# A change to a kernel

A Trainium2 kernel in raw Bass. Each change is traced through the code before it is run; then its result is given, and at the end why.

## The inputs

From the reference program:

~~~python
D_MODEL = 1024
BATCH = 1
SEQ = 128
DEPTH = 2
DEC_BATCH = 1
DEC_SEQ = 512
PAST_LEN = 128
GRID_W = 64
HEAD_DIM = 64
NA_HEADS = 4
NA_WIN_ROWS = 8
NA_WIN_COLS = 16
NA_QCOLS = 16
NA_KCOLS = 32
POOL_GROUPS = 4
POOL_GW = 64
POOL_WINDOWS = (2, 4, 8, 16)
MLA_HEADS = 4
MLA_Q_RANK = 256
MLA_KV_RANK = 128
MLA_NOPE = 64
MLA_ROPE = 32
MLA_V = 64
SWA_HEADS = 4
SWA_KV_HEADS = 2
SWA_WINDOW = 128
SWA_BLOCK = 128
D_FF = 4 * D_MODEL
Q_BLOCK = 128
ROPE_THETA = 10000.0
EPS = 1e-6
NEG = -1e30
IN_SIZES = (NA_HEADS * HEAD_DIM, NA_HEADS * HEAD_DIM, NA_HEADS * HEAD_DIM,
            POOL_GROUPS * POOL_GW,
            MLA_Q_RANK, MLA_KV_RANK, MLA_ROPE,
            SWA_HEADS * HEAD_DIM, SWA_KV_HEADS * HEAD_DIM, SWA_KV_HEADS * HEAD_DIM)
IN_COLS = sum(IN_SIZES)
MIX_WIDTH = NA_HEADS * HEAD_DIM + POOL_GROUPS * POOL_GW + MLA_HEADS * MLA_V + SWA_HEADS * HEAD_DIM
kernel_name = 'hybrid_dit_parallel_heads_step'
~~~

The reference program's inputs, by name, type and shape:

~~~text
x_prompt: float32 [1, 128, 1024]
x_sample: float32 [1, 512, 1024]
cache_na_k: float32 [1, 2, 128, 4, 64]
cache_na_v: float32 [1, 2, 128, 4, 64]
cache_mla_ckv: float32 [1, 2, 128, 128]
cache_mla_kpe: float32 [1, 2, 128, 32]
cache_swa_k: float32 [1, 2, 128, 2, 64]
cache_swa_v: float32 [1, 2, 128, 2, 64]
c: float32 [1, 1024]
c_ctx: float32 [1024]
norm1: float32 [2, 1024]
norm2: float32 [2, 1024]
w_ada: float32 [2, 1024, 6144]
b_ada: float32 [2, 6144]
w_in: float32 [2, 1024, 1952]
w_out: float32 [2, 1024, 1024]
na_q_norm: float32 [2, 64]
na_k_norm: float32 [2, 64]
na_rpb: float32 [2, 4, 15, 31]
pool_w: float32 [2, 4, 64, 64]
pool_scale: float32 [2, 256]
mla_q_a_norm: float32 [2, 256]
mla_w_uq: float32 [2, 256, 384]
mla_kv_norm: float32 [2, 128]
mla_w_ukv: float32 [2, 128, 512]
mla_q_norm: float32 [2, 96]
mla_k_norm: float32 [2, 96]
swa_q_norm: float32 [2, 64]
swa_k_norm: float32 [2, 64]
swa_sink: float32 [2, 4]
mlp_w1: float32 [2, 1024, 4096]
mlp_w2: float32 [2, 4096, 1024]
~~~

## The kernel

This version passes the check below. Parts that the changes do not touch are left out, as marked.

~~~python
from contextlib import ExitStack
import numpy as np
import concourse.bass as bass
from concourse import mybir
ALU = mybir.AluOpType
ACT = mybir.ActivationFunctionType
AX_X = mybir.AxisListType.X
F32 = mybir.dt.float32
F32R = mybir.dt.float32r
P = 128
D = 1024
KC = D // P
DEPTH = 2
CTX, LAT, PAST = 128, 512, 128
NTOK = CTX + LAT
NT = NTOK // P
# ... lines 17 to 22 left out
EPS = 1e-6
# ... lines 24 to 28 left out
KV_RANK, Q_RANK, NOPE, ROPE, DV = 128, 256, 64, 32, 64
QK = NOPE + ROPE
# ... lines 31 to 64 left out
GAINS = {"na_q_norm": 64, "na_k_norm": 64, "swa_q_norm": 64, "swa_k_norm": 64, "mla_q_a_norm": 256,
         "mla_q_norm": 96, "mla_k_norm": 96, "mla_kv_norm": 128, "swa_sink": 4}
GAIN_AT = dict(zip(GAINS, np.cumsum([0, *GAINS.values()])[:-1].tolist()))
NGAIN = sum(GAINS.values())
# ... lines 69 to 116 left out
        self.at = {s[:-1]: i for i, s in enumerate(steps)}
# ... lines 118 to 123 left out
    def __call__(self, ins, sem=None):
        sem = self.own if sem is None else sem
# ... lines 126 to 129 left out
def hybrid_kernel(nc, a, o):
# ... lines 131 to 137 left out
        before = sum(2 if p[1] == "C" else 1 for p in pairs[:i])
# ... lines 139 to 141 left out
    def at(name, off, shape, dt=F32):
        size = int(np.prod(shape[1:]))
        assert off + size <= room, (name, off + size, room)
        return nc.alloc_sbuf_tensor_at(name, shape, dt, offset=base + 4 * off)
# ... lines 146 to 164 left out
    gains = sb("gains", [P, NGAIN])
    cache_in = sb("cache_in", [P, 128 + 32 + 256 + 128])
    rope_d = sb("rope_d", [P, 2, 4, HD])
    rope_c = sb("rope_c", [P, 2, 4, ROPE])
# ... lines 169 to 185 left out
    A0 = top[0]
# ... lines 187 to 210 left out
    rstds = [at("rstd", A0 + 12192, [P, NTOK]), at("rstd_z", G0, [P, NTOK])]
    c_q = at("c_q", A0, [P, 4, NTOK])
    c_k = at("c_k", A0 + 2560, [P, 4, NTOK + PAST])
    c_v = at("c_v", A0 + 5632, [P, NT + 1, 256])
    T0 = A0 + 7168
    cq_st = at("cq_st", T0, [P, NT, Q_RANK])
    ckv_st = at("ckv_st", T0 + 8480, [P, NT, KV_RANK + ROPE])
    q_st = at("q_st", T0, [P, NT, 4 * QK])
    k_st = at("k_st", T0 + 2080, [P, NT + 1, 4, QK])
    cqT_hi = at("cqT_hi", T0 + 4384, [P, 2, NTOK], F32R)
    cqT_lo = at("cqT_lo", T0 + 5664, [P, 2, NTOK], F32R)
# ... lines 222 to 235 stand in the diff
    a_q = at("a_q", A0, [P, 2, NTOK])
    a_k = at("a_k", A0 + 2560, [P, 2, NTOK + PAST])
    a_v = at("a_v", A0 + 4096, [P, NCB, 2, 256])
    a_vx = at("a_vx", A0 + 6144, [P, 2, 256])
    a_bias = at("a_bias", A0 + 6656, [P, 8, 4, 48])
    d_q = at("d_q", A0 + 8192, [P, 2, NTOK])
    d_k = at("d_k", A0 + 10752, [P, NTOK + PAST])
    d_v = at("d_v", A0 + 11520, [P, NT + 1, P])
    T1 = A0 + 12288
# ... lines 245 to 259 left out
    with ctx:
# ... lines 261 to 263 left out
        def sem(name):
            return ctx.enter_context(nc.semaphore(name))
        x_in_dma, vec_dma, const_dma, gain_dma = sem("x_in_dma"), sem("vec_dma"), sem("const_dma"), sem("gain_dma")
        cache_dma, pool_w_dma = sem("cache_dma"), sem("pool_w_dma")
# ... lines 268 to 276 left out
        consts_set = sem("consts_set")
        pool_chain = sem("pool_chain")
# ... lines 279 to 284 stand in the diff
        w_hi_ready, p_read, t_act, m_act = sem("w_hi_ready"), sem("p_read"), sem("t_act"), sem("m_act")
        cond_exp, ada_rows, sq_ready, sqrt_ready = sem("cond_exp"), sem("ada_rows"), sem("sq_ready"), sem("sqrt_ready")
        h_hi_ready, st_sq, st_sqrt, t_hi = sem("h_hi_ready"), sem("st_sq"), sem("st_sqrt"), sem("t_hi")
# ... lines 288 to 295 left out
        h_lo_ready, st_mean, st_normed = sem("h_lo_ready"), sem("st_mean"), sem("st_normed")
# ... lines 297 to 390 left out
        def wait_unit_done(eng, n):
# ... lines 392 to 401 left out
            elif kind == "up":
                eng.wait_ge(p_done, proj_at[(l, "ukv", NT)] + 1)
            elif kind == "cq" and u[2] == 0:
                eng.wait_ge(cq_half, l + 1)
# ... lines 406 to 413 stand in the diff
            if n == "k":
                return k_st[:, :, :, :].rearrange("p t h w -> p (t h) w")
# ... lines 416 to 419 left out
        def sq_of(n):
            if n == "q":
                return sq_up[:, :].rearrange("p (g w) -> p g w", w=QK)
# ... lines 423 to 456 left out
        def wait_ada(eng, u):
            eng.wait_ge(ada_dma[ada_place(u)], 16 * (len(ada_before(u)) + 1))
# ... lines 459 to 487 stand in the diff
            return u // 48, 4 * ADA_GROUPS[k // 4] if k < 16 else k
        SEGMENTS = ((0, 0, CTX), (1, CTX, NTOK))
        def build_table(do, eng, b, sem):
# ... lines 491 to 493 left out
            mask = col_mask[:, {0: 0, 1: 1, 2: 1, 3: 2}[b], :].unsqueeze(1).unsqueeze(1)
            do(eng.tensor_tensor(a_table[b][:, :, :, :], bias, mask.broadcast_to([P, 4, 8, KCOLS]), ALU.add), sem)
        block = ctx.enter_context(nc.Block())
        @block.sync
        def _(sp):
# ... lines 499 to 558 left out
            sp.dma_start(rope_d[:, :, :, :], a["rope_d"]).then_inc(const_dma, 16)
            sp.dma_start(rope_c[:, :, :, :], a["rope_c"]).then_inc(const_dma, 16)
            sp.dma_start(band[:, :, :], a["band"]).then_inc(const_dma, 16)
            sp.dma_start(col_mask[:, :, :], a["col_mask"]).then_inc(const_dma, 16)
            for l in range(DEPTH):
                U = 45 * l
                if l:
                    sp.wait_ge(z_lo_ready, 2 * W1_PER_LAYER * l)
                    sp.wait_ge(st_normed, norm_at(l - 1, "swkv") + 1)
# ... lines 568 to 571 left out
                for k, name in enumerate(("mla_q_norm", "mla_k_norm")):
                    sp.dma_start(gcol[0:NOPE, k:k + 1], a[name][l, 0:NOPE].unsqueeze(1)).then_inc(gcol_dma, 16)
                for name, w in GAINS.items():
                    sp.dma_start(gains[:, GAIN_AT[name]:GAIN_AT[name] + w],
                                 a[name][l].unsqueeze(0).broadcast_to([P, w])).then_inc(gain_dma, 16)
                sp.dma_start(cache_in[:, 0:128], a["cache_mla_ckv"][0, l]).then_inc(cache_dma, 16)
                sp.dma_start(cache_in[:, 128:160], a["cache_mla_kpe"][0, l]).then_inc(cache_dma, 16)
                sp.dma_start(cache_in[:, 160:416], a["cache_na_k"][0, l].rearrange("t h d -> t (h d)")).then_inc(cache_dma, 16)
                sp.dma_start(cache_in[:, 416:544], a["cache_swa_k"][0, l].rearrange("t h d -> t (h d)")).then_inc(cache_dma, 16)
# ... lines 581 to 606 left out
                sp.wait_ge(st_normed, norm_at(l, "nak") + 1)
# ... lines 608 to 615 left out
                sp.wait_ge(st_mean, norm_at(l, "swkv") + 1)
                sp.dma_start(pool_band[:, :, :, :], a["pool_band"]).then_inc(band_dma, 16)
                sp.wait_ge(st_normed, norm_at(l, "swkv") + 1)
# ... lines 619 to 645 left out
        def _(pool):
# ... lines 647 to 661 left out
            def normalise(l, kinds):
                for pair in [p for kind in kinds for p in attention_pairs(kind)]:
                    i = pair_at[(l, *pair)]
                    pool.wait_ge(rinv_ready, i + 1)
# ... lines 666 to 672 stand in the diff
                pool.wait_ge(bias_scaled, l + 1)
                pool.wait_ge(p_done, proj_at[(l, "pool", NT - 1)] + 1)
# ... lines 675 to 680 left out
        def _(act):
# ... lines 682 to 687 left out
            def split_hi(n):
                if n >= len(units):
                    return
                act.wait_ge(w_dma[n % 2], dma_count(n))
                if n >= 2:
                    wait_unit_done(act, n - 2)
                w = unit_width(n)
                copy(w_hi[:, n % 2, 0:w], w_raw[:, n % 2, 0:w], w_hi_ready)
# ... lines 696 to 702 left out
            def ada_tick(first, k):
                unit = ada_ticks_of(first)[k][1]
# ... lines 705 to 710 left out
            def ada_ticks(first, ks):
                for k in ks:
                    ada_tick(first, k)
# ... lines 714 to 726 left out
            def first_norm(l):
                if l:
# ... lines 729 to 734 left out
                    split_hi(45 * l + 1)
                    take_rstd(l)
                    ada_ticks(48 * l, range(5, 10))
                else:
                    root_x(0)
                    ada_ticks(0, range(5))
# ... lines 741 to 752 stand in the diff
                if c % 2:
# ... lines 754 to 761 left out
            def h_halves(nrm, chunks=range(KC)):
                l, sh = nrm // 2, (SHIFT1, SHIFT2)[nrm % 2]
                for c in chunks:
                    act.wait_ge(acol_ready, 3 * l + 1 + c // 4)
                    act.wait_ge(mod_ready, 12 * l + 2 + 2 * (c // 4))
                    act.wait_ge(hf_ready, KC * l + c + 1)
                    if c in H_DVE:
                        for m, s, e in SEGMENTS:
                            do(nc.scalar.activation(h_hi[:, c, s:e], hf[:, c % 4, s:e], ACT.Identity,
                                                    bias=mod[:, l % 2, sh + c, m:m + 1]), h_hi_ready if m else None)
                    else:
                        for m, s, e in SEGMENTS:
                            do(nc.scalar.activation(hf[:, c % 4, s:e], hf[:, c % 4, s:e], ACT.Identity,
                                                    scale=acol[:, c, m:m + 1], bias=mod[:, l % 2, sh + c, m:m + 1]))
                        copy(h_hi[:, c, :], hf[:, c % 4, :], h_hi_ready)
            def load_exp():
                do(nc.scalar.activation(warm[:, :], cexp[:, 0:1], ACT.Exp))
            def evacuate(l, n, t, dst, src_cols):
# ... lines 780 to 782 left out
                if n == "ukv":
                    v = src.rearrange("p (h c) -> p h c", h=4)
                    s = kv_scale[:, t:t + 1] if t < NT else None
                    copy(k_st[:, t, :, 0:NOPE], v[:, :, 0:NOPE], scale=s)
                    copy(c_v[:, t, :].rearrange("p (h d) -> p h d", h=4), v[:, :, NOPE:NOPE + DV], p_read, scale=s)
                else:
                    copy(dst, src[:, 0:src_cols], p_read)
            def square(l, n):
# ... lines 791 to 801 stand in the diff
                do(nc.scalar.activation(out, x, ACT.Square), st_sq)
            def root(l, n):
                act.wait_ge(st_mean, norm_at(l, n) + 1)
                do(nc.scalar.activation(hstat[:, :], hstat[:, :], ACT.Sqrt), st_sqrt)
            def turn(l, n, part):
# ... lines 807 to 810 left out
                elif n == "ckv":
# ... lines 812 to 881 left out
            def row(ap, n):
                return ap.rearrange("(r c) -> r c", r=n)
            for l in range(DEPTH):
                for r, src, n in ((R_ADA, a["b_ada"][l], 48), (R_N1, a["norm1"][l], 8), (R_N2, a["norm2"][l], 8),
                                  (R_PS, a["pool_scale"][l], 2), (R_C, a["c_ctx"], 8), (R_C + 8, a["c"][0], 8),
                                  (R_QA, a["mla_q_a_norm"][l], 2), (R_KV, a["mla_kv_norm"][l], 1)):
                    act.dma_start(vec_in[r:r + n, l, :], row(src, n)).then_inc(vec_dma, 16)
# ... lines 889 to 899 left out
            for l in range(DEPTH):
                U = 45 * l
                late = 48 * l + 16
                first_norm(l)
                def unit(n, name, dst, cols, root_of=None, tiles=NT, split=True, first=0):
                    if split:
                        split_hi(U + n + 1)
                    for t in range(first, tiles):
                        evacuate(l, name, t, dst(t), cols)
                        if t == 1 and root_of:
                            root(l, root_of)
                unit(0, "cq", lambda t: cq_st[:, t, :], 256, split=False)
                ada_ticks(late, late_ticks(l, 1))
                turn(l, "cq", 0)
# ... lines 914 to 935 stand in the diff
                    unit(3, "naq", lambda t: st[:, 0, t, :], 256, first=first, tiles=tiles, split=False)
# ... lines 937 to 942 stand in the diff
                for h in range(4):
                    turn(l, "k", h)
# ... lines 945 to 949 left out
                attention(l, "C", {0: lambda: naq(2, 3), 2: lambda: naq(3, 4), 10: lambda: naq(4, NT),
                                   11: lambda: square(l, "naq"), 12: nak_begins})
                unit(4, "nak", lambda t: st[:, 1, t, :], 256, "naq", first=1)
# ... lines 953 to 1060 left out
        def _(dve):
# ... lines 1062 to 1095 left out
            def ada_ticks(first, ks):
                for k in ks:
                    ada_tick(first, k)
# ... lines 1099 to 1139 left out
            def low_halves(l, i, names):
                for name in names:
                    dve.wait_ge(x_hi_ready, 8 * (4 * l + i) + X_MADE.index(name) + 1)
                    do(V.tensor_tensor(x_of("lo", name)[:, i, :], x_of("raw", name)[:, i, :], f32(x_of("hi", name)[:, i, :]),
                                       ALU.subtract), x_lo_ready)
# ... lines 1145 to 1153 left out
            def h_of(l):
                nrm, sh, rstd = 2 * l, SHIFT1, rstds[0]
                dve.wait_ge(m_act, acc_ix.last_reader(acc_ix.at[(l, "rstd")])[1])
                def lo(c):
                    dve.wait_ge(h_hi_ready, KC * l + c + 1)
                    if c not in H_DVE:
                        do(V.tensor_tensor(h_lo[:, c, :], hf[:, c % 4, :], f32(h_hi[:, c, :]), ALU.subtract), h_lo_ready)
                        return
                    for m, s, e in SEGMENTS:
                        do(V.scalar_tensor_tensor(h_lo[:, c, s:e], hf[:, c % 4, s:e], mod[:, l % 2, sh + c, m:m + 1],
# ... lines 1164 to 1186 stand in the diff
            def norm(l, n):
# ... lines 1188 to 1194 stand in the diff
                do(V.tensor_reduce(hs, sq_of(n), AX_X, ALU.add))
                do(V.tensor_scalar(hstat[:, :], hstat[:, :], 1.0 / w, EPS, ALU.mult, ALU.add), st_mean)
                dve.wait_ge(st_sqrt, norm_at(l, n) + 1)
                do(V.reciprocal(hstat[:, :], hstat[:, :]))
                shape = list(x.shape)
                do(V.tensor_tensor(x, x, hs.unsqueeze(len(shape) - 1).broadcast_to(shape), ALU.mult))
                row = gains[:, GAIN_AT[gain]:GAIN_AT[gain] + w]
                for _ in shape[1:-1]:
                    row = row.unsqueeze(1)
# ... lines 1204 to 1213 left out
                cos, sin = [rope_d[:, k].unsqueeze(2).broadcast_to(list(x.shape)) for k in range(2)]
                do(V.tensor_tensor(tmp[0], x, cos, ALU.mult))
                swapped(tmp[1], x, sin)
                do(V.tensor_tensor(x, tmp[0], tmp[1], ALU.add), st_normed)
            def swapped(out, x, sin):
                w = x.shape[3] // 4
                for f in range(2):
# ... lines 1221 to 1244 stand in the diff
                do(V.scalar_tensor_tensor(kv_out[:, :], ckv_st[:, 0, 0:KV_RANK], kv_scale[:, 0:1], row, ALU.mult, ALU.mult),
                   st_normed)
            def take_ckv(l):
# ... lines 1248 to 1269 stand in the diff
                if first == 0:
                    row = gain_row("mla_q_norm").broadcast_to([P, 4, ROPE])
                    do(V.tensor_tensor(q_rope[:, 0], q[:, 0], row, ALU.mult))
                    first = 1
                x, out, sin = q[:, first:end], q_rope[:, first:end], q_rope_sin[:, first - 1:end - 1]
                cos_tab, sin_tab = [rope_q[:, k, first - 1:end - 1].unsqueeze(2).broadcast_to(list(x.shape)) for k in range(2)]
                do(V.tensor_tensor(out, x, cos_tab, ALU.mult))
# ... lines 1277 to 1283 stand in the diff
                do(V.scalar_tensor_tensor(each, each, 1.0 / QK, eps_q[:, 0:NT].unsqueeze(2).broadcast_to([P, NT, 4]),
                                          ALU.mult, ALU.add), st_mean)
                beside_root()
                dve.wait_ge(st_sqrt, norm_at(l, "q") + 1)
                do(V.reciprocal(hstat[:, :], hstat[:, :]))
                x = st_of("q")
                do(V.tensor_tensor(x[:, :, NOPE:QK], q_rope[:, :, :, :].rearrange("p t h w -> p (t h) w"),
                                   hs.unsqueeze(2).broadcast_to([P, 20, ROPE]), ALU.mult))
                dve.wait_ge(out_ckv, 32 * (l + 1))
# ... lines 1293 to 1305 stand in the diff
                i = trans_ix.at[(l, n, part)]
                dve.wait_ge(t_hi, 3 * l + {"cq": 0, "ckv": 2}[n] + part + 1)
# ... lines 1308 to 1316 left out
            def attention(l, kind_list):
# ... lines 1318 to 1323 left out
                def maxima(i, pair):
# ... lines 1325 to 1333 left out
                    if kind == "D" and b is not None:
                        lo = max(b - 1, 0)
# ... lines 1336 to 1375 left out
            def add_gated(d, gate, b, sem):
# ... lines 1377 to 1380 left out
                do(V.scalar_tensor_tensor(x, lat_part, gate[:, 1:2], x, ALU.mult, ALU.add), sem)
# ... lines 1382 to 1389 left out
            do(V.tensor_scalar(cexp[:, :], cexp[:, :], 1.0, None, ALU.add))
# ... lines 1391 to 1396 left out
            do(V.memset(hstat[:, :], 1.0))
            for l in range(DEPTH):
# ... lines 1399 to 1409 stand in the diff
                late = 48 * l + 16
                h_of(l)
                split_lo(U + 2)
                take_ckv(l)
# ... lines 1414 to 1436 stand in the diff
                split_lo(U + 5)
                split_lo(U + 6)
# ... lines 1439 to 1488 left out
                def take_plain(n, row):
                    dve.wait_ge(plain_done, 2 * PLAIN * l + 2 * units[n][3] + row + 1)
# ... lines 1491 to 1602 left out
        def _(pe):
# ... lines 1604 to 1657 left out
            def ada_tick(first, k):
                turned, unit = ada_ticks_of(first)[k]
# ... lines 1660 to 1667 left out
                if unit:
                    u = first + unit[1]
                    wait_ada(pe, u)
                    if u % 4 == 0 and u:
                        pe.wait_ge(ada_rows, u // 4 - (first % 48 != 32 and unit[1] >= 4))
# ... lines 1673 to 1683 left out
            def ada_ticks(first, ks):
                for k in ks:
                    ada_tick(first, k)
# ... lines 1687 to 1708 left out
            def first_norm(l):
                wait_read(trans_ix, did["t"] - 1, t_act, t_dve)
                wait_read(trans_ix, did["t"] - 2, t_act, t_dve)
                if l:
                    ada_ticks(48 * l, range(4))
                    begin_acc((l, "sum1"))
                    token_sums(l, 0)
                    token_sums(l, 1)
# ... lines 1717 to 1734 stand in the diff
            def project_cq(l, ks):
                if ks[0] == 0:
                    if did["p"]:
                        pe.wait_ge(p_read, did["p"])
                    wait_read(acc_ix, acc_ix.at[(l, "rstd")], m_act, m_dve)
                    if l:
                        wait_read(acc_ix, acc_ix.at[(l, "sum1")], m_act, m_dve)
                half = KC // 2
                for k in ks:
                    n = 45 * l + k // half
                    pe.wait_ge(w_lo_ready, splits(n))
                    w = [x[:, n % 2, 0:half * MLA_W].rearrange("p (k c) -> p k c", k=half) for x in (w_hi, w_lo)]
                    pe.wait_ge(h_lo_ready, l * KC + k + 1)
                    for t in range(NT):
                        tok = slice(P * t, P * t + P)
                        for q, (x, r) in enumerate(((h_hi, 0), (h_lo, 0), (h_hi, 1))):
                            last = M.matmul(bank(CQ_BANKS[t])[:, 0:MLA_W], x[:, k, tok], w[r][:, k % half, :],
                                            start=k == 0 and q == 0, stop=k == KC - 1 and q == 2)
                        if k == KC - 1:
                            last.then_inc(p_done, 1)
                            did["p"] += 1
                    if k == half - 1:
                        last.then_inc(cq_half, 1)
            def project(l, n, name, tiles=range(NT), half=None):
                s = n % 2
                pe.wait_ge(w_lo_ready, splits(n))
                for t in tiles:
                    i = proj_at[(l, name, t)]
                    assert i == did["p"]
                    if i >= 2:
                        pe.wait_ge(p_read, i - 1)
                    tok = slice(P * t, P * t + P)
                    if name == "uq":
                        w = [x[:, s, 0:768].rearrange("p (k c) -> p k c", k=2) for x in (w_hi, w_lo)]
                        x, cols, kk = (cqT_hi[:, :, tok], cqT_lo[:, :, tok]), 4 * QK, 2
                    elif name == "ukv":
                        w = [x[:, s, 768:1280].rearrange("p (k c) -> p k c", k=1) for x in (w_hi, w_lo)]
                        x = [y[:, tok].unsqueeze(1) for y in (ckvT_hi, ckvT_lo)]
                        cols, kk = 512, 1
                    else:
                        w = [x[:, s, 0:unit_width(n)].rearrange("p (k c) -> p k c", k=KC) for x in (w_hi, w_lo)]
                        x, cols, kk = (h_hi[:, :, tok], h_lo[:, :, tok]), unit_width(n) // KC, KC
                    for k in range(kk) if half is None else range(4 * half, 4 * half + 4):
                        for q, (p, r) in enumerate(((0, 0), (1, 0), (0, 1))):
                            last = M.matmul(bank(proj_bank(i))[:, 0:cols], x[p][:, k, :], w[r][:, k, :],
                                            start=k == 0 and q == 0, stop=k == kk - 1 and q == 2)
                    if half == 0:
                        continue
                    last.then_inc(p_done, 1)
                    did["p"] += 1
            def attention(l, kind_list, before_turn):
# ... lines 1786 to 1823 left out
                def turn(i, pair):
# ... lines 1825 to 1877 left out
            for l in range(DEPTH):
# ... lines 1879 to 1882 left out
                late = 48 * l + 16
                pe.wait_ge(p_read, proj_at[(l, "cq", 1)] + 1)
                pe.wait_ge(ckv_read, NT * l + 2)
# ... lines 1886 to 1888 left out
                pe.wait_ge(ckv_read, NT * (l + 1))
                for c in range(2):
                    transpose_step((l, "cq", c), [(cq_st[:, t, P * c:P * c + P], P * t) for t in range(NT)])
                ada_ticks(late, late_ticks(l, 2))
                pe.wait_ge(cache_dma, 64 * (l + 1))
                transpose_step((l, "ckv", 0), [(ckv_st[:, t, 0:P], P * t) for t in range(NT)]
                               + [(cache_in[:, 0:P], NTOK)])
                ada_ticks(late, late_ticks(l, 3))
                pe.wait_ge(t_dve, KC + 3 * l + 2)
# ... lines 1898 to 1905 stand in the diff
                    transpose_step((l, "k", h), [(k_st[:, t, h, :], P * t) for t in range(NT + 1)])
# ... lines 1907 to 1912 stand in the diff
                q_head(3)
                pe.wait_ge(st_normed, norm_at(l, "k") + 1)
# ... lines 1915 to 1917 left out
                project(l, U + 3, "naq", range(1, 2))
                quiet()
                def naq_half(t, half):
                    project(l, U + 3, "naq", range(t, t + 1), half)
# ... lines 1922 to 1937 left out
                pe.wait_ge(st_normed, norm_at(l, "naq") + 1)
# ... lines 1939 to 1941 left out
                pe.wait_ge(st_normed, norm_at(l, "nak") + 1)
# ... lines 1943 to 1948 left out
                pe.wait_ge(st_normed, norm_at(l, "swq") + 1)
# ... lines 1950 to 1952 left out
                pe.wait_ge(st_normed, norm_at(l, "swkv") + 1)
# ... lines 1954 to 2078 left out
                for row in range(2):
                    pe.wait_ge(z_scaled, 2 * w1_index(first) + row + 1)
# ... lines 2081 to 2108 left out
def constants():
# ... lines 2110 to 2112 left out
    for name, width in (("rope_d", HD), ("rope_c", ROPE)):
        quarter = width // 4
        freqs = (THETA ** (-np.arange(quarter, dtype=np.float32) / np.float32(quarter))).astype(np.float32)
        tab = np.zeros((2, LAT, 2, 2, quarter), np.float32)
# ... lines 2117 to 2133 left out
    for g, w in enumerate(POOL_WINDOWS):
        for side in range(2):
            o = np.arange(EDGE)[None, :] - REACH * side
            lo, hi = o - w // 2, o - w // 2 + w
            lo, hi = (lo, np.minimum(hi, P)) if side else (np.maximum(lo, 0), hi)
# ... lines 2139 to 2160 left out
~~~

## The check

Each version is built for the chip and then run in the instruction-level simulator with its race detector on. The run must end, and the outputs must be finite and agree with the reference within bounds. A version can fail by a data race, a semaphore race, a deadlock, NaN or inf, wrong values, a read of memory that it has not written, or a refusal by the build. The simulator fills memory that was never written with NaN and refuses most reads of bytes that still belong to an earlier tile.

## Change 1, to the kernel above

~~~diff
--- before.py
+++ after.py
@@ -222,14 +222,15 @@
     ckvT_hi = at("ckvT_hi", T0 + 6944, [P, NTOK + PAST], F32R)
     ckvT_lo = at("ckvT_lo", T0 + 7712, [P, NTOK + PAST], F32R)
     kv_out = at("kv_out", T0 + 9280, [P, KV_RANK])
-    sq_cq = at("sq_cq", T0 + 2080, [P, NT, Q_RANK])
-    sq_ckv = at("sq_ckv", T0 + 3360, [P, NT, KV_RANK + ROPE])
+    sq_cq = at("sq_cq", A0 + 5632, [P, NT, Q_RANK])
+    sq_ckv = at("sq_ckv", A0 + 4512, [P, NT, KV_RANK + ROPE])
     sq_up = at("sq_up", T0 + 4384, [P, NT * 4 * QK])
     sq_k = at("sq_k", T0 + 6304, [P, (NT + 1) * 4 * NOPE])
     R0 = A0 + 2560
     q_rope, q_rope_sin = at("q_rope", R0, [P, NT, 4, ROPE]), at("q_rope_sin", R0 + 640, [P, 4, 4, ROPE])
     rope_q, rope_k = at("rope_q", R0 + 1152, [P, 2, 4, ROPE]), at("rope_k", R0 + 1408, [P, 2, 4, ROPE])
     k_rope, kpe_stat = at("k_rope", R0 + 1664, [P, 2, 4, ROPE]), at("kpe_stat", R0 + 1920, [P, 8])
+    old_sq = at("old_sq", R0 + 2752, [P, ROPE])
     kv_scale, eps_q = at("kv_scale", R0 + 1928, [P, 8]), at("eps_q", R0 + 1936, [P, 8])
     pr_c = at("pr_c", T0, [P, 2, 2, NT * P])
     pt_c = at("pt_c", T0 + 2560, [P, 2, 2, NT * P])
@@ -279,6 +280,7 @@
         dv_ready = sem("dv_ready")
         t_done, p_done, m_done, y_done = sem("t_done"), sem("p_done"), sem("m_done"), sem("y_done")
         cq_half, ckv_read = sem("cq_half"), sem("ckv_read")
+        ckv_squared, cq_squared, k_placed = sem("ckv_squared"), sem("cq_squared"), sem("k_placed")
         ada_used, ada_turned = sem("ada_used"), sem("ada_turned")
         scored, turned, pv_done = sem("scored"), sem("turned"), sem("pv_done")
         act_chain = sem("act_chain")
@@ -406,8 +408,14 @@
             else:
                 eng.wait_ge(p_done, proj_at[(l, kind, NT - 1)] + 1)
         NORMS = ("ckv", "q", "k", "naq", "nak", "swq", "swkv")
+        def turned_halves(x, s):
+            return x.rearrange("p t (f s w) -> p t f s w", f=2, s=2)[:, :, :, s, :]
+        def gain_row(name):
+            return gains[:, GAIN_AT[name] + NOPE:GAIN_AT[name] + QK].unsqueeze(1)
         def norm_at(l, n):
             return l * len(NORMS) + NORMS.index(n)
+        def square_at(l, n):
+            return l * (len(NORMS) - 1) + NORMS.index(n) - 1
         def st_of(n):
             if n == "q":
                 return q_st[:, :, :].rearrange("p t (h w) -> p (t h) w", w=QK)
@@ -459,29 +467,26 @@
         IN_ATTENTION, EARLY = 20, 2
         LAG = {"C": 2, "AD": 3}
         def late_ticks(l, stage):
-            cuts = (0, 0, 2, 4, 6, 10, 18)
+            cuts = (0, 0, 2, 4, 7, 9, 14, 19, 20)
             return range(cuts[stage], cuts[stage + 1])
-        TWO_BANKS = [(("turn", (k - 5) // 4) if k >= 5 and k % 4 == 1 else None, ("unit", k) if k < 16 else None)
-                     for k in range(18)]
+        TWO_BANKS = [(None, ("unit", k)) for k in range(16)]
+        for q, k in ((3, 16), (2, 14), (1, 8), (0, 5)):
+            TWO_BANKS.insert(k, (("turn", q), None))
         ONE_BANK = [(("turn", k // 5), None) if k % 5 == 4 else (None, ("unit", k - k // 5)) for k in range(20)]
-        FIRST_TICKS = []
+        ROW_TICKS = [(None, ("unit", k)) for k in range(4)]
         for q in range(4):
-            FIRST_TICKS += [(None, ("unit", 4 * q + k)) for k in range(4)] + [(("turn", q), None)]
-        LATER_TICKS = [(None, ("unit", k)) for k in range(4)]
-        for q in range(4):
-            LATER_TICKS += [(None, ("unit", k)) for k in range(4 * q + 4, min(4 * q + 5, 16))] + [(("turn", q), None)]
-            LATER_TICKS += [(None, ("unit", k)) for k in range(4 * q + 5, min(4 * q + 8, 16))]
-        TURN_ENDS = ((0, 5, 10, 15, 20), (0, 6, 11, 16, 20))
-        def turn_slice(l, q):
-            ends = TURN_ENDS[l > 0]
-            return range(ends[q], ends[q + 1])
+            ROW_TICKS += [(None, ("unit", k)) for k in range(4 * q + 4, min(4 * q + 5, 16))] + [(("turn", q), None)]
+            ROW_TICKS += [(None, ("unit", k)) for k in range(4 * q + 5, min(4 * q + 8, 16))]
+        TURN_ENDS = (0, 6, 11, 16, 20)
+        def turn_slice(q):
+            return range(TURN_ENDS[q], TURN_ENDS[q + 1])
         def ada_acc_bank(first, k):
             return 6 if first % 48 == 32 else (2, 1)[k // 4 % 2] if first % 48 == 0 else 4 + k // 4 % 2
         def ada_turn_bank(first, q):
             return 6 if first % 48 == 32 else 3 if first % 48 == 0 else 4 + q % 2
         def ada_ticks_of(first):
             if first % 48 == 0:
-                return LATER_TICKS if first else FIRST_TICKS
+                return ROW_TICKS
             return ONE_BANK if first % 48 == 32 else TWO_BANKS
         def ada_unit_place(u):
             k = u % 48
@@ -666,7 +671,33 @@
                     v = probs(i, pair)
                     do(pool.tensor_tensor(v, v, rinv[:, i % 3, :].unsqueeze(2).broadcast_to(list(v.shape)), ALU.mult),
                        p_normed)
+            def rope_tables():
+                for tab, name in ((rope_q, "mla_q_norm"), (rope_k, "mla_k_norm")):
+                    row = gain_row(name).broadcast_to([P, 4, ROPE])
+                    do(pool.tensor_tensor(tab[:, 0], rope_c[:, 0], row, ALU.mult))
+                    for s in range(2):
+                        do(pool.tensor_tensor(turned_halves(tab[:, 1], s), turned_halves(rope_c[:, 1], s),
+                                              turned_halves(row, 1 - s), ALU.mult))
+            def rope_of_k():
+                kpe, old = ckv_st[:, :, KV_RANK:KV_RANK + ROPE], cache_in[:, 128:160].unsqueeze(1)
+                do(pool.tensor_tensor(k_rope[:, 0], kpe[:, 1:NT], rope_k[:, 0], ALU.mult))
+                for s in range(2):
+                    do(pool.tensor_tensor(turned_halves(k_rope[:, 1], s), turned_halves(kpe[:, 1:NT], 1 - s),
+                                          turned_halves(rope_k[:, 1], s), ALU.mult))
+                each = [k_rope[:, k].unsqueeze(2).broadcast_to([P, 4, 4, ROPE]) for k in range(2)]
+                do(pool.tensor_tensor(k_st[:, 1:NT, :, NOPE:QK], each[0], each[1], ALU.add))
+                row = gain_row("mla_k_norm").broadcast_to([P, 4, ROPE])
+                do(pool.tensor_tensor(k_st[:, 0, :, NOPE:QK], kpe[:, 0:1].broadcast_to([P, 4, ROPE]), row, ALU.mult))
+                do(pool.tensor_tensor(k_st[:, NT, :, NOPE:QK], old.broadcast_to([P, 4, ROPE]), row, ALU.mult), k_placed)
             for l in range(DEPTH):
+                pool.wait_ge(ckv_read, NT * (l + 1))
+                do(pool.tensor_tensor(sq_ckv[:, :, :], ckv_st[:, :, :], ckv_st[:, :, :], ALU.mult), ckv_squared)
+                pool.wait_ge(const_dma, 64)
+                pool.wait_ge(gain_dma, 16 * len(GAINS) * (l + 1))
+                pool.wait_ge(cache_dma, 64 * (l + 1))
+                rope_tables()
+                do(pool.tensor_tensor(sq_cq[:, :, :], cq_st[:, :, :], cq_st[:, :, :], ALU.mult), cq_squared)
+                rope_of_k()
                 normalise(l, "C")
                 pool.wait_ge(p_read, proj_at[(l, "swkv", NT - 1)] + 1)
                 do(pool.tensor_copy(d_v[:, 0:NT, :], st[:, 0, :, 128:256]), dv_ready)
@@ -741,12 +772,17 @@
                     take_rstd(0)
                     ada_ticks(0, range(5, 10))
                     split_hi(0)
-                h_halves(2 * l, range(1))
-                ada_ticks(48 * l, range(10, 15))
-                h_halves(2 * l, range(1, 4))
-                if l == 0:
+                if l:
+                    ada_ticks(48 * l, range(10, 15))
+                    h_halves(2 * l, range(2))
+                    ada_ticks(48 * l, range(15, 20))
+                    h_halves(2 * l, range(2, 4))
+                else:
+                    h_halves(0, range(1))
+                    ada_ticks(0, range(10, 15))
+                    h_halves(0, range(1, 4))
+                    ada_ticks(0, range(15, 20))
                     split_hi(1)
-                ada_ticks(48 * l, range(15, 20))
                 h_halves(2 * l, range(4, KC))
                 split_hi(45 * l + 2)
             def scale_halves(l, c):
@@ -791,11 +827,6 @@
                 i = norm_at(l, n)
                 if i and n != "k":
                     act.wait_ge(st_mean, i)
-                if n == "ckv":
-                    act.wait_ge(ckv_read, NT * (l + 1))
-                    do(nc.scalar.activation(sq_ckv[:, :, :], ckv_st[:, :, :], ACT.Square))
-                    do(nc.scalar.activation(sq_cq[:, :, :], cq_st[:, :, :], ACT.Square), st_sq)
-                    return
                 out, x = sq_of(n), st_of(n)
                 if n == "k":
                     x = k_st[:, :, :, 0:NOPE].rearrange("p t h w -> p (t h) w")
@@ -914,22 +945,22 @@
                 turn(l, "cq", 1)
                 ada_ticks(late, late_ticks(l, 2))
                 turn(l, "ckv", 0)
-                square(l, "ckv")
+                split_hi(U + 3)
                 ada_ticks(late, late_ticks(l, 3))
-                unit(2, "uq", lambda t: q_st[:, t, :], 4 * QK, tiles=2, split=False)
+                unit(2, "uq", lambda t: q_st[:, t, :], 4 * QK, tiles=3, split=False)
                 root(l, "ckv")
-                unit(2, "uq", lambda t: q_st[:, t, :], 4 * QK, first=2, split=False)
+                unit(2, "uq", lambda t: q_st[:, t, :], 4 * QK, first=3, split=False)
                 square(l, "q")
                 ada_ticks(late, late_ticks(l, 4))
                 act.wait_ge(st_normed, norm_at(l, "ckv") + 1)
-                unit(2, "ukv", lambda t: None, 0, None, NT + 1, split=False)
+                unit(2, "ukv", lambda t: None, 0, tiles=3, split=False)
+                root(l, "q")
+                unit(2, "ukv", lambda t: None, 0, first=3, tiles=NT + 1, split=False)
+                ada_ticks(late, late_ticks(l, 5))
+                square(l, "k")
+                ada_ticks(late, late_ticks(l, 6))
                 act.dma_start(o["mla_ckv_new"][0, l], kv_out[:, :]).then_inc(out_ckv, 16)
                 act.dma_start(o["mla_kpe_new"][0, l], ckv_st[:, 0, KV_RANK:KV_RANK + ROPE]).then_inc(out_ckv, 16)
-                square(l, "k")
-                root(l, "q")
-                split_hi(U + 3)
-                ada_ticks(late, late_ticks(l, 5))
-                split_hi(U + 4)
                 act.wait_ge(gcol_dma, 32 * (l + 1))
                 act.wait_ge(rpb_dma, 32 * DEPTH)
                 def naq(first, tiles):
@@ -937,6 +968,7 @@
                 turn(l, "q", 0)
                 turn(l, "q", 1)
                 root(l, "k")
+                split_hi(U + 4)
                 naq(0, 1)
                 turn(l, "q", 2)
                 turn(l, "q", 3)
@@ -1164,23 +1196,26 @@
                                                   f32(h_hi[:, c, s:e]), ALU.add, ALU.subtract), h_lo_ready if m else None)
                 for c in range(KC):
                     if c == 2:
-                        ada_ticks(48 * l, turn_slice(l, 1))
+                        ada_ticks(48 * l, turn_slice(1))
                         if l == 0:
                             split_lo(0)
+                            lo(0)
                     if c == 4:
                         if l == 0:
+                            lo(2)
+                            lo(3)
                             split_lo(1)
-                        ada_ticks(48 * l, turn_slice(l, 2))
+                        ada_ticks(48 * l, turn_slice(2))
                         scales(nrm, 4, 4)
-                    if c == 6:
-                        ada_ticks(48 * l, turn_slice(l, 3))
                     if c in H_DVE:
                         for m, s, e in SEGMENTS:
                             do(V.scalar_tensor_tensor(hf[:, c % 4, s:e], xT[:, c, s:e], acol[:, c, m:m + 1], rstd[:, s:e],
                                                       ALU.mult, ALU.mult), hf_ready if m else None)
                     else:
                         do(V.tensor_tensor(hf[:, c % 4, :], xT[:, c, :], rstd[:, :], ALU.mult), hf_ready)
-                    if c >= 2:
+                    if c == 5:
+                        ada_ticks(48 * l, turn_slice(3))
+                    if c >= 2 and (l or c not in (2, 4, 5)):
                         lo(c - 2)
                 lo(KC - 2)
                 lo(KC - 1)
@@ -1188,7 +1223,7 @@
                 gain, w, g = {"naq": ("na_q_norm", HD, 20), "nak": ("na_k_norm", HD, 20),
                               "swq": ("swa_q_norm", HD, 20), "swkv": ("swa_k_norm", HD, 10)}[n]
                 x = st_of(n)
-                dve.wait_ge(st_sq, norm_at(l, n) + 1)
+                dve.wait_ge(st_sq, square_at(l, n) + 1)
                 hs = hstat[:, 0:g]
                 if n == "swkv":
                     hs = hs.rearrange("p (t h) -> p t h", h=2)
@@ -1221,24 +1256,15 @@
                     for s in range(2):
                         to, of = (2 * f + s) * w, (2 * f + 1 - s) * w
                         do(V.tensor_tensor(out[:, :, :, to:to + w], x[:, :, :, of:of + w], sin[:, :, :, to:to + w], ALU.mult))
-            def turned_halves(x, s):
-                return x.rearrange("p t (f s w) -> p t f s w", f=2, s=2)[:, :, :, s, :]
-            def gain_row(name):
-                return gains[:, GAIN_AT[name] + NOPE:GAIN_AT[name] + QK].unsqueeze(1)
-            def rope_tables():
-                for tab, name in ((rope_q, "mla_q_norm"), (rope_k, "mla_k_norm")):
-                    row = gain_row(name).broadcast_to([P, 4, ROPE])
-                    do(V.tensor_tensor(tab[:, 0], rope_c[:, 0], row, ALU.mult))
-                    for s in range(2):
-                        do(V.tensor_tensor(turned_halves(tab[:, 1], s), turned_halves(rope_c[:, 1], s),
-                                           turned_halves(row, 1 - s), ALU.mult))
             def norm_latents(l):
-                dve.wait_ge(st_sq, norm_at(l, "ckv") + 1)
+                dve.wait_ge(ckv_squared, l + 1)
                 do(V.tensor_reduce(hstat[:, 0:NT], sq_ckv[:, :, 0:KV_RANK], AX_X, ALU.add))
                 do(V.tensor_scalar(hstat[:, :], hstat[:, :], 1.0 / KV_RANK, EPS, ALU.mult, ALU.add), st_mean)
                 do(V.tensor_reduce(kpe_stat[:, 0:NT], sq_ckv[:, :, KV_RANK:KV_RANK + ROPE], AX_X, ALU.add))
-                do(V.tensor_reduce(eps_q[:, 0:NT], sq_cq[:, :, :], AX_X, ALU.add))
-                do(V.tensor_scalar(eps_q[:, 0:NT], eps_q[:, 0:NT], EPS / Q_RANK, EPS * EPS, ALU.mult, ALU.add))
+                old = cache_in[:, 128:160]
+                do(V.tensor_tensor(old_sq[:, :], old, old, ALU.mult))
+                do(V.tensor_reduce(kpe_stat[:, NT:NT + 1], old_sq[:, :], AX_X, ALU.add))
+                do(V.tensor_scalar(kpe_stat[:, 0:NT + 1], kpe_stat[:, 0:NT + 1], 1.0 / QK, EPS, ALU.mult, ALU.add))
                 dve.wait_ge(st_sqrt, norm_at(l, "ckv") + 1)
                 do(V.reciprocal(kv_scale[:, 0:NT], hstat[:, 0:NT]))
                 row = gains[:, GAIN_AT["mla_kv_norm"]:GAIN_AT["mla_kv_norm"] + KV_RANK]
@@ -1248,22 +1274,10 @@
                 for t in range(NT):
                     dve.wait_ge(p_read, proj_at[(l, "cq", t)] + 1)
                     do(V.tensor_copy(ckv_st[:, t, :], bank(CQ_BANKS[t])[:, UW:MLA_W]), ckv_read)
-            def rope_of_k():
-                kpe, old = ckv_st[:, :, KV_RANK:KV_RANK + ROPE], cache_in[:, 128:160].unsqueeze(1)
-                do(V.tensor_tensor(k_rope[:, 0, 0:1, :], old, old, ALU.mult))
-                do(V.tensor_reduce(kpe_stat[:, NT:NT + 1], k_rope[:, 0, 0:1, :], AX_X, ALU.add))
-                do(V.tensor_scalar(kpe_stat[:, 0:NT + 1], kpe_stat[:, 0:NT + 1], 1.0 / QK, EPS, ALU.mult, ALU.add))
-                do(V.tensor_tensor(k_rope[:, 0], kpe[:, 1:NT], rope_k[:, 0], ALU.mult))
-                for s in range(2):
-                    do(V.tensor_tensor(turned_halves(k_rope[:, 1], s), turned_halves(kpe[:, 1:NT], 1 - s),
-                                       turned_halves(rope_k[:, 1], s), ALU.mult))
-            def place_rope_of_k():
-                kpe, old = ckv_st[:, :, KV_RANK:KV_RANK + ROPE], cache_in[:, 128:160].unsqueeze(1)
-                each = [k_rope[:, k].unsqueeze(2).broadcast_to([P, 4, 4, ROPE]) for k in range(2)]
-                do(V.tensor_tensor(k_st[:, 1:NT, :, NOPE:QK], each[0], each[1], ALU.add))
-                row = gain_row("mla_k_norm").broadcast_to([P, 4, ROPE])
-                do(V.tensor_tensor(k_st[:, 0, :, NOPE:QK], kpe[:, 0:1].broadcast_to([P, 4, ROPE]), row, ALU.mult))
-                do(V.tensor_tensor(k_st[:, NT, :, NOPE:QK], old.broadcast_to([P, 4, ROPE]), row, ALU.mult))
+            def queries_eps(l):
+                dve.wait_ge(cq_squared, l + 1)
+                do(V.tensor_reduce(eps_q[:, 0:NT], sq_cq[:, :, :], AX_X, ALU.add))
+                do(V.tensor_scalar(eps_q[:, 0:NT], eps_q[:, 0:NT], EPS / Q_RANK, EPS * EPS, ALU.mult, ALU.add))
             def rope_of_q(l, first, end):
                 dve.wait_ge(p_read, proj_at[(l, "uq", end - 1)] + 1)
                 q = q_st[:, :, :].rearrange("p t (h c) -> p t h c", h=4)[:, :, :, NOPE:QK]
@@ -1277,7 +1291,7 @@
                 swapped(sin, x, sin_tab)
                 do(V.tensor_tensor(out, out, sin, ALU.add))
             def norm_q(l, beside_root):
-                dve.wait_ge(st_sq, norm_at(l, "q") + 1)
+                dve.wait_ge(st_sq, square_at(l, "q") + 1)
                 hs = hstat[:, 0:20]
                 do(V.tensor_reduce(hs, sq_of("q"), AX_X, ALU.add))
                 each = hs.rearrange("p (t h) -> p t h", h=4)
@@ -1293,13 +1307,14 @@
                 do(V.tensor_tensor(x[:, :, 0:NOPE], x[:, :, 0:NOPE], hs.unsqueeze(2).broadcast_to([P, 20, NOPE]), ALU.mult),
                    st_normed)
             def norm_k(l):
-                dve.wait_ge(st_sq, norm_at(l, "k") + 1)
+                dve.wait_ge(st_sq, square_at(l, "k") + 1)
                 do(V.tensor_reduce(hstat[:, :], sq_of("k"), AX_X, ALU.add))
                 hs = hstat[:, :].rearrange("p (t h) -> p t h", h=4)
                 do(V.scalar_tensor_tensor(hs, hs, 1.0 / QK, kpe_stat[:, 0:NT + 1].unsqueeze(2).broadcast_to([P, NT + 1, 4]),
                                           ALU.mult, ALU.add), st_mean)
                 dve.wait_ge(st_sqrt, norm_at(l, "k") + 1)
                 do(V.reciprocal(hstat[:, :], hstat[:, :]))
+                dve.wait_ge(k_placed, l + 1)
                 x = st_of("k")
                 do(V.tensor_tensor(x, x, hstat[:, :].unsqueeze(2).broadcast_to(list(x.shape)), ALU.mult), st_normed)
             def turn(l, n, part):
@@ -1399,11 +1414,11 @@
                 U = 45 * l
                 mean(2 * l)
                 if l:
-                    ada_ticks(48 * l, turn_slice(l, 0))
+                    ada_ticks(48 * l, turn_slice(0))
                     scales(2 * l, 0, 4)
                 invert(2 * l)
                 if l == 0:
-                    ada_ticks(0, range(5))
+                    ada_ticks(0, turn_slice(0))
                     scales(0, 0, 4)
                 else:
                     split_lo(U + 1)
@@ -1414,23 +1429,20 @@
                 dve.wait_ge(const_dma, 64)
                 dve.wait_ge(gain_dma, 16 * len(GAINS) * (l + 1))
                 dve.wait_ge(cache_dma, 64 * (l + 1))
-                ada_ticks(late, late_ticks(l, 1))
-                rope_tables()
                 turn(l, "cq", 0)
                 turn(l, "cq", 1)
-                ada_ticks(late, late_ticks(l, 2))
                 turn(l, "ckv", 0)
                 ada_ticks(late, late_ticks(l, 3))
                 norm_latents(l)
-                rope_of_k()
-                place_rope_of_k()
-                rope_of_q(l, 0, 3)
-                rope_of_q(l, 3, NT)
-                norm_q(l, lambda: ada_ticks(late, late_ticks(l, 4)))
                 split_lo(U + 3)
-                ada_ticks(late, late_ticks(l, 5)[0:4])
+                queries_eps(l)
+                def beside_root():
+                    ada_ticks(late, late_ticks(l, 5))
+                    rope_of_q(l, 0, NT)
+                norm_q(l, beside_root)
+                ada_ticks(late, late_ticks(l, 6))
                 norm_k(l)
-                ada_ticks(late, late_ticks(l, 5)[4:])
+                ada_ticks(late, late_ticks(l, 7))
                 split_lo(U + 4)
                 attention(l, "C")
                 norm(l, "naq")
@@ -1717,18 +1729,16 @@
                     ada_ticks(48 * l, range(4, 7))
                     pe.wait_ge(y_read, did["y"])
                     spread_rstd(l)
-                    ada_ticks(48 * l, range(7, 16))
+                    ada_ticks(48 * l, range(7, 19))
                     project_cq(l, range(1))
-                    ada_ticks(48 * l, range(16, 19))
-                    project_cq(l, range(1, 2))
                     ada_ticks(48 * l, range(19, 20))
-                    project_cq(l, range(2, KC))
+                    project_cq(l, range(1, KC))
                 else:
                     ada_ticks(0, range(4))
                     spread_rstd(0)
-                    ada_ticks(0, range(4, 15))
+                    ada_ticks(0, range(4, 16))
                     project_cq(0, range(1))
-                    ada_ticks(0, range(15, 19))
+                    ada_ticks(0, range(16, 19))
                     project_cq(0, range(1, 2))
                     ada_ticks(0, range(19, 20))
                     project_cq(0, range(2, KC))
@@ -1898,8 +1908,10 @@
                 project(l, U + 2, "uq")
                 ada_ticks(late, late_ticks(l, 4))
                 pe.wait_ge(t_dve, KC + 3 * l + 3)
-                project(l, U + 2, "ukv", range(NT + 1))
-                ada_ticks(late, late_ticks(l, 5))
+                for t in range(NT + 1):
+                    project(l, U + 2, "ukv", range(t, t + 1))
+                    ada_ticks(late, late_ticks(l, 5)[t:t + 1])
+                ada_ticks(late, late_ticks(l, 6))
                 def q_head(h):
                     transpose_step((l, "q", h), [(q_st[:, t, QK * h:QK * h + QK], P * t) for t in range(NT)])
                 def k_head(h):
@@ -1907,6 +1919,7 @@
                 pe.wait_ge(st_normed, norm_at(l, "q") + 1)
                 q_head(0)
                 q_head(1)
+                ada_ticks(late, late_ticks(l, 7))
                 pe.wait_ge(ada_reduced, 12 * l + 7)
                 project(l, U + 3, "naq", range(1))
                 q_head(2)
~~~

### Trace

1. Hunks in order.
 - Buffers: `sq_cq` moves to A0+5632, `sq_ckv` to A0+4512; `old_sq` is new at R0+2752.
 - Semaphores: `ckv_squared`, `cq_squared`, `k_placed` are new.
 - Helpers: `turned_halves` and `gain_row` are hoisted; `square_at` is new.
 - Tick tables: new `cuts`, `TWO_BANKS`, `ROW_TICKS`, `TURN_ENDS`.
 - GpSimd: new `rope_tables`, `rope_of_k`, and the two squares at the top of each layer.
 - ScalarE: `first_norm` reordered; the "ckv" branch of `square` removed; `split_hi`, `root` and tick stages moved in the layer body.
 - VectorE: `h_of` reordered; norm waits use `square_at`; `norm_latents` split, with `queries_eps` separate; `norm_k` waits `k_placed`; layer body reordered.
 - TensorE: tick ranges in `first_norm`, ticks between the "ukv" tiles, stages 6 and 7.

2. Addresses, in 4-byte words from A0. `eps_q` is 2560+1936 = 4496 to 4504. `sq_ckv` is 4512 to 5312 (5*160). `old_sq` is 5312 to 5344. `sq_cq` is 5632 to 6912 (5*256). `c_k` is 2560 to 5632 and `c_v` is 5632 to 7168. So the small buffers do not overlap one another, but `sq_cq` covers exactly `c_v[:, 0:5]`, and `sq_ckv` and `old_sq` lie in `c_k`. At T0 = 7168, `cq_st` takes T0 to T0+1280, while `q_st` takes T0 to T0+1920. These aliases need ordering, checked in steps 5 to 8.

3. Tick tables. The inserts at 16, 14, 8, 5 shift earlier ones, leaving turns at 5, 9, 16, 19 and units 0 to 15 elsewhere. The stages are 1: 0-1, 2: 2-3, 3: 4-6, 4: 7-8, 5: 9-13, 6: 14-18, 7: 19. VectorE runs 3, 5, 6, 7, which hold all four turns; ScalarE runs 1 to 6, which hold all sixteen units; TensorE's printed lines run 2 to 7, its stage 1 being in left-out lines. The bodies of `ada_tick` on ScalarE and VectorE are partly left out; ScalarE's printed line takes only `[1]`, the unit, which fits. `ROW_TICKS` has turns at 5, 10, 15, 19, and `TURN_ENDS` (0, 6, 11, 16, 20) puts one in each slice.

4. Can `h_of` with l = 0 hang? At c=2 VectorE takes turn 1, splits weight 0 and runs `lo(0)`; c=3 runs `lo(1)`; c=4 runs `lo(2)`, `lo(3)`, `split_lo(1)`, then slice 2. Loop c=5 skips, c=6 and 7 run `lo(4)`, `lo(5)`, and the tail runs 6 and 7, so each chunk occurs once. `hf` slot 0 is rewritten at c=4, after `lo(0)`. ScalarE makes chunk 0, ticks 10-14, chunks 1-3, ticks 15-19, then `split_hi(1)`. TensorE's ticks 16-18 for the last units follow `project_cq(0, range(1))`, whose `lo(0)` is already available. Tick 19, a turn, is taken by VectorE only after hf chunk 5. No cycle shows in the printed lines.

5. Who orders GpSimd's read of `cq_st` against its overwriter? GpSimd runs, per layer:
 `pool.wait_ge(ckv_read, NT * (l + 1))`, the `sq_ckv` product, three waits, six operations of `rope_tables()`, then
 `do(pool.tensor_tensor(sq_cq[:, :, :], cq_st[:, :, :], cq_st[:, :, :], ALU.mult), cq_squared)`.
 ScalarE overwrites those bytes in `unit(2, "uq", lambda t: q_st[:, t, :], 4 * QK, tiles=3, split=False)`: tile 0 writes T0 to T0+384, tile 1 to T0+768, tile 2 to T0+1152, and tile 3 passes the end of `cq_st` at 1280. Before the change, ScalarE itself did the square in `square(l, "ckv")`, ahead of "uq" on its own queue. That call is now replaced by `split_hi(U + 3)`, and no wait on `cq_squared` stands in its place.

6. Can an indirect path still order it? For l = 0, the "uq" projection follows `pe.wait_ge(t_dve, KC + 3 * l + 2)` = 10, which VectorE satisfies through `turn(l, "cq", 0)` and `turn(l, "cq", 1)`; neither waits for GpSimd in its printed head. Those turns follow TensorE's transposes of `cq_st`, so TensorE's reads are ordered, but GpSimd's read is a separate branch from `ckv_read`. VectorE's first wait on GpSimd in this stretch is `dve.wait_ge(ckv_squared, l + 1)` in `norm_latents`, after the turns and stage-3 ticks; its wait for `cq_squared` is only in `queries_eps`, after `norm_latents` and `split_lo(U + 3)`. ScalarE reaches `root(l, "ckv")` only after three "uq" tiles. Even the `st_mean` it waits there depends only on `ckv_squared`, which precedes the `cq_st` read on GpSimd. The left-out lines of `evacuate` are unchanged and cannot name the new semaphore; they would need a wait on some event behind it. The printed producers behind it (`eps_q`, `st_mean` for "q", `k_placed`) come later than "uq": `st_mean` for "q" itself needs `square(l, "q")`, which follows all five tiles on ScalarE. A wait on those would be circular. So the write to `q_st[:, 0, :]` and GpSimd's read of `cq_st[:, 0, :]` are unordered. The Trainium skill's overview says the engines run in parallel and synchronize only through semaphores, and unsynchronized access to one memory is a hazard. This is a finding.

7. Same question for the new place of `sq_cq`. `evacuate` for "ukv" writes `c_v[:, t, :]`: t=0 covers 5632 to 5888, the first 256 words of `sq_cq`; t=2 ends at 6400. ScalarE waits only `act.wait_ge(st_normed, norm_at(l, "ckv") + 1)`, signalled by the `kv_out` operation at the end of `norm_latents`. The read, `V.tensor_reduce(eps_q[:, 0:NT], sq_cq[:, :, :], AX_X, ALU.add)`, is now later on VectorE, after `split_lo(U + 3)`. The wait for "q" statistics, `root(l, "q")`, comes after three "ukv" tiles. TensorE's "ukv" waits `t_dve` for the ckv turn, also earlier. Thus tiles 0 to 2 of `c_v` race both with GpSimd's write and with VectorE's reduction. A second finding of the same kind.

8. Remaining moved reads. `rope_of_q` reads `rope_q`, written by GpSimd before `cq_squared`, for which `queries_eps` waits earlier on VectorE. `norm_k` multiplies the rope columns of `k_st` after `dve.wait_ge(k_placed, l + 1)`. `old_sq` is written and read by VectorE under `cache_dma`. The `c_k` alias is overwritten only by turns after `st_normed` for "k", hence after `k_placed`. These close.

9. Counts and legality. `st_sq` now rises six times a layer: q 1, k 2, up to swkv 6; layer 1's q waits `square_at` + 1 = 7, which agrees. New GpSimd operands are all SBUF tensors, so the skill's rule that GpSimd cannot access PSUM is kept. `k_placed` and both square semaphores rise once per layer.

10. A hang in the late stage? VectorE's `beside_root` needs TensorE's turn 1, issued after "ukv" tile 0, and "uq" evacuations already made. ScalarE's `root(l, "q")` needs `st_mean`, issued by VectorE before `beside_root`. TensorE's unit 12 comes in stage 6, after VectorE can take turn 1. No cycle appears.

11. Weighing: steps 5 and 6 give an unordered read of `cq_st` against the `q_st` write on every schedule, met in layer 0; step 7 follows with `sq_cq` against `c_v`. Wrong numbers could also follow, but the race detector should meet the unordered accesses first. The forecast is a data race.

Verdict before the run: it fails with a data race (chance of passing: 4 in 100).

### Result

The version failed with a data race.

~~~text
RaceCondition: Single-core race (core 0)
WRITE(q_st_109) without proper synchronization with prior op READ(cq_st_107) which is Pool instruction #24, but this WRITE is only synchronized with Pool instructions through #11.
Prior Instruction I-707 :  PL TensorTensor wait:S[pool_chain]>=12 out=[dt.float32@sq_cq_116_set:[[1280, 128], [1, 1280]]] in=[dt.float32@cq_st_107_set:[[1280, 128], [1, 1280]], dt.float32@cq_st_107_set:[[1280, 128], [1, 1280]]] op=AluOpType.mult  update:S[cq_squared]++1
Current Instruction I-1126 : ACT Activation wait:S[p_done]>=6 out=[dt.float32@q_st_109_set:[[1920, 128], [1, 384]]] in=[dt.float32@ps_set+512:[[4096, 128], [1, 384]], 0, 1, 0] func=ActivationFunctionType.Copy  update:S[p_read]++1
~~~

## Trying a fix

Steps 5 and 6 found this: Pool I-707 is the `sq_cq` product reading `cq_st`, ACT I-1126 the first "uq" evacuation, 384 words into `q_st`, synchronized only through Pool #11 instead of #24. `cq_squared` must gate ScalarE. Step 7's `sq_cq`/`c_v` twin needs its VectorE reduction finished before "ukv".

~~~diff
--- before.py
+++ after.py
@@ -948,4 +948,5 @@
                 split_hi(U + 3)
                 ada_ticks(late, late_ticks(l, 3))
+                act.wait_ge(cq_squared, l + 1)
                 unit(2, "uq", lambda t: q_st[:, t, :], 4 * QK, tiles=3, split=False)
                 root(l, "ckv")
@@ -954,4 +955,5 @@
                 ada_ticks(late, late_ticks(l, 4))
                 act.wait_ge(st_normed, norm_at(l, "ckv") + 1)
+                act.wait_ge(st_mean, norm_at(l, "q") + 1)
                 unit(2, "ukv", lambda t: None, 0, tiles=3, split=False)
                 root(l, "q")
~~~

The first wait puts all "uq" writes behind GpSimd's square. The second puts "ukv" behind `queries_eps`: the "q" `st_mean` follows it on VectorE and needs only `square(l, "q")`, already issued by ScalarE, so no cycle appears. Both counts rise again only after later ScalarE work. The risk is a hidden race of the new GpSimd writes or moved buffers with left-out aliases, or an ada tick that waits across the reordered stages. Chance of passing: 77 in 100.

The patched version passed the check.

The pass confirms that the reported race is cured; the patched version was not run on a chip. The `st_mean` wait was not tested alone, so step 7's race is not proven by a run. It orders more than needed: "ukv" tiles 0 to 2 also wait for the "q" reduction. The forecast's "needs only `square(l, "q")`" is false: VectorE first passes `dve.wait_ge(st_sqrt, norm_at(l, "ckv") + 1)` and `dve.wait_ge(cq_squared, l + 1)`. ScalarE and GpSimd issue what these need before the new `st_mean` wait, so they make no cycle. The forecast also rested on left-out tick lines; that the run ended settles that they close no cycle.

## Why change 1 failed

The rule is the code's aliasing plus the Trainium skill's overview page: engines run in parallel and are ordered only by semaphores. Before the change, `square(l, "ckv")` squared `cq_st` on ScalarE ahead of the "uq" writes, and ScalarE's own wait on that square's increment ordered them. The change moves that square to GpSimd, and ScalarE waits for nothing that GpSimd raises after it. A chip is exposed too: an early ScalarE write would feed queries into `sq_cq` and so `eps_q` (not run).

The trace in hindsight. One claim in step 6 is false: in the printed lines GpSimd reaches `k_placed` without waiting for "uq" or anything after it, so `k_placed` need not come later than "uq" and a ScalarE wait on it would not be circular. Step 6's conclusion stands, since ScalarE has no such wait in the printed lines and the left-out lines, being unchanged, cannot name the new semaphore. Steps 5 and 6 decide the case. Step 7's second fault was not reported, and no run isolated it; in the patched version "ukv" waits for a signal that VectorE raises after its reduction of `sq_cq`. Step 8's cover for `rope_q` still holds there, because `rope_tables()` stays ahead of the `sq_cq` product. Steps 4, 6, 7, 8 and 10 leaned on left-out tick, `evacuate` and `turn` lines; the message settles step 6.

To carry over. When an operation moves to another engine, find every access by another engine that writes bytes it reads, or reads or writes bytes it writes, aliases included. Check that a wait, or a chain of waits through other engines, orders each of them before or after the operation.
